# A change to a kernel

A Trainium2 kernel in raw Bass. Each change is traced through the code before it is run; then its result is given, and at the end why.

## The inputs

From the reference program:

~~~python
D_MODEL = 1024
BATCH = 1
SEQ = 256
DEPTH = 2
CTX_LEN = 256
GRID_W = 64
N_MOD = 9
D_FF = 2816
FFN_RES = 0.5
POOL_WIDTH = 256
POOL_WINDOWS = (2, 4, 8, 16)
POOL_GROUP = POOL_WIDTH // 4
DN_HEADS = 4
DN_DK = 64
DN_DV = 64
DN_CONV = 5
DN_CHUNK = 64
DN_QK = DN_HEADS * DN_DK
DN_VW = DN_HEADS * DN_DV
DN_CONV_CH = 2 * DN_QK + DN_VW
ATT_HEADS = 8
ATT_KV = 2
ATT_GROUP = ATT_HEADS // ATT_KV
ATT_HD = 64
ATT_BLOCK = 128
ROPE_BASE = 10000.0
N_BRANCH = 3
MIX_WIDTH = POOL_WIDTH + DN_VW + ATT_HEADS * ATT_HD
IN_SPLITS = (POOL_WIDTH, DN_CONV_CH, DN_VW, 4 * DN_HEADS,
             ATT_HEADS * ATT_HD, ATT_KV * ATT_HD, ATT_KV * ATT_HD, N_BRANCH * D_MODEL)
IN_COLS = POOL_WIDTH + DN_CONV_CH + DN_VW + 4 * DN_HEADS + ATT_HEADS * ATT_HD + 2 * ATT_KV * ATT_HD + N_BRANCH * D_MODEL
kernel_name = "hybrid_pool_deltanet_gqa_prefix_dit"
F32 = jnp.float32
_drawn_inputs = setup_inputs
def setup_inputs(seed: int = 0) -> dict:
    key = jax.random.key(seed)
    ks = iter(jax.random.split(key, 40))
    D = D_MODEL
    nrm = lambda shape, scale: jax.random.normal(next(ks), shape, F32) * scale
    gain = lambda shape: 1.0 + nrm(shape, 0.02)
    a_log = jnp.log(jax.random.uniform(next(ks), (DEPTH, 2, DN_HEADS), F32, 1.0, 16.0))
    dt = jnp.exp(jax.random.uniform(next(ks), (DEPTH, 2, DN_HEADS), F32, np.log(1e-3), np.log(1e-1)))
    dt_bias = dt + jnp.log(-jnp.expm1(-dt))
    w_branch = jnp.concatenate([nrm((DEPTH, POOL_WIDTH, D), POOL_WIDTH ** -0.5),
                                nrm((DEPTH, DN_VW, D), DN_VW ** -0.5),
                                nrm((DEPTH, ATT_HEADS * ATT_HD, D), (ATT_HEADS * ATT_HD) ** -0.5)], axis=1)
    return {
        "x": nrm((BATCH, SEQ, D), 1.0),
        "c": nrm((BATCH, D), 1.0),
        "ctx": nrm((BATCH, CTX_LEN, D), 1.0),
        "c_ctx": nrm((D,), 1.0),
        "w_ada": nrm((DEPTH, D, N_MOD * D), 0.5 * D ** -0.5),
        "b_ada": nrm((DEPTH, N_MOD * D), 0.02),
        "norm_ffn1": gain((DEPTH, D)),
        "w_ffn1_in": nrm((DEPTH, D, 2 * D_FF), D ** -0.5),
        "w_ffn1_out": nrm((DEPTH, D_FF, D), D_FF ** -0.5),
        "norm_mix": gain((DEPTH, D)),
        "w_in": nrm((DEPTH, D, IN_COLS), D ** -0.5),
        "pool_w": nrm((DEPTH, 4, POOL_GROUP, POOL_GROUP), POOL_GROUP ** -0.5),
        "pool_scale": gain((DEPTH, POOL_WIDTH)),
        "dn_conv": nrm((DEPTH, DN_CONV, DN_CONV_CH), DN_CONV ** -0.5),
        "dn_a_log": a_log,
        "dn_dt_bias": dt_bias,
        "dn_norm": gain((DEPTH, DN_DV)),
        "q_norm": gain((DEPTH, ATT_HD)),
        "k_norm": gain((DEPTH, ATT_HD)),
        "w_branch": w_branch,
        "w_out": nrm((DEPTH, D, D), D ** -0.5),
        "norm_ffn2": gain((DEPTH, D)),
        "w_ffn2_in": nrm((DEPTH, D, 2 * D_FF), D ** -0.5),
        "w_ffn2_out": nrm((DEPTH, D_FF, D), D_FF ** -0.5),
        "norm_final": gain((D,)),
    }
def setup_inputs(seed=0):
    import zlib
    import numpy as np
    out = dict(_drawn_inputs(seed))
    spreads = {}
    factors = {'norm_ffn1': 8.0,
     'norm_mix': 8.0,
     'pool_scale': 8.0,
     'dn_norm': 8.0,
     'q_norm': 8.0,
     'k_norm': 8.0,
     'norm_ffn2': 8.0,
     'norm_final': 2.794}
    for name, (base, spread) in spreads.items():
        noise = np.random.default_rng([zlib.crc32(name.encode()), seed]).standard_normal(out[name].shape)
        drawn = base * np.exp(spread * noise) if base else spread * noise
        out[name] = __import__('jax').numpy.asarray(drawn.astype(out[name].dtype))
    for name, factor in factors.items():
        out[name] = (out[name] * factor).astype(out[name].dtype)
    return out
~~~

## The kernel

This version passes the check below. Parts that the changes do not touch are left out, as marked.

~~~python
from contextlib import ExitStack
import numpy as np
import concourse.bass as bass
from concourse import mybir
F32 = mybir.dt.float32
F32R = mybir.dt.float32r
ACT = mybir.ActivationFunctionType
ALU = mybir.AluOpType
AXX = mybir.AxisListType.X
P = 128
D = 1024
KD = D // P
LAT, CTX = 256, 256
TOK = LAT + CTX
TT = TOK // P
# ... lines 16 to 21 left out
HD = 64
# ... lines 23 to 34 left out
FFN_STAGE = (0, 2, 3, 5)
# ... lines 36 to 41 left out
ADA_FIRST = 2 * KD
# ... lines 43 to 54 left out
N_GATE = 3 * KD
GATE_BLOCK, BRANCH_BLOCK = N_PROJ, N_PROJ + N_GATE
# ... lines 57 to 62 left out
PREP_POINTS = 4
# ... lines 64 to 86 left out
N_KEEP = 384
# ... lines 88 to 97 left out
def build_program(nc, a):
    with ExitStack() as ctx:
        def sb(name, shape, dt=F32, at=ctx):
            return at.enter_context(nc.sbuf_tensor(name, shape, dt))
        def sem(name):
            return ctx.enter_context(nc.semaphore(name))
# ... lines 104 to 112 left out
        h_hi = sb("h_hi", [P, KD, TOK], F32R)
        h_lo = sb("h_lo", [P, KD, TOK], F32R)
# ... lines 115 to 119 left out
        buf_a = sb("buf_a", [P, 2, TOK])
        buf_b = sb("buf_b", [P, 2, TOK])
        rms = sb("rms", [P, TOK])
        inv = sb("inv", [P, TOK])
        consts = sb("consts", [P, N_KEEP])
        with ExitStack() as s:
            c_wide = sb("c_wide", [P, 2, D], at=s)
        with ExitStack() as s:
            masks_r = sb("masks_r", [P, N_CONST - N_KEEP], F32R, at=s)
        ident_r = masks_r[:, C_IDR - N_KEEP:C_IDR - N_KEEP + P]
        masks = sb("masks", [P, N_CONST - N_KEEP])
        gate_sums = nc.dram_tensor("gate_sums", (DEPTH, N_GATE, P, TOK), F32, kind="Internal")
        ones = sb("ones", [P, P])
# ... lines 133 to 135 left out
        nfin = sb("nfin", [P, KD])
        c_in = sb("c_in", [P, KD, 2])
# ... lines 138 to 143 left out
        ident = consts[:, C_ID:C_ID + P]
        swap = consts[:, C_SWAP:C_SWAP + P]
        head_ones = consts[:, C_HEADS:C_HEADS + P]
        cos = masks[:, C_COS - N_KEEP:C_COS - N_KEEP + LAT]
        sin = masks[:, C_SIN - N_KEEP:C_SIN - N_KEEP + LAT]
        def tri(d):
            return masks[:, d * P:(d + 1) * P]
        low_mask = masks[:, C_LOW - N_KEEP:C_HALF - N_KEEP]
        def side_rows(z):
            return masks[:, C_HALF - N_KEEP + 2 + z:C_HALF - N_KEEP + 3 + z]
        def half_minus(h, z):
            return masks[:, C_HALF - N_KEEP + 4 + 2 * h + z:C_HALF - N_KEEP + 5 + 2 * h + z]
        def half_rows(h, r):
            return masks[r, C_HALF - N_KEEP + 2 + h:C_HALF - N_KEEP + 3 + h]
        def mask_never(d):
            return masks_r[:, C_MIN - N_KEEP + d * P:C_MIN - N_KEEP + (d + 1) * P].rearrange(
                "p (o n) -> p o n", o=1).to_broadcast([P, 4, P])
        def mask_level(i):
            return masks[:, C_LV - N_KEEP + i * P:C_LV - N_KEEP + (i + 1) * P].rearrange(
                "p (z o n) -> p z o n", z=2, o=1).to_broadcast([P, 2, 4, 64])
# ... lines 164 to 169 stand in the diff
        with ExitStack() as s:
            out_t = sb("out_t", [P, KD, LAT], at=s)
        mixer = ctx.enter_context(ExitStack())
# ... lines 173 to 177 left out
        v_nat = sb("v_nat", [P, TT, P], at=s)
        pool_nat = sb("pool_nat", [P, TT, 2 * P], at=s)
# ... lines 180 to 191 left out
        k_nat = sb("k_nat", [P, TT, 2 * P], at=s)
# ... lines 193 to 198 left out
        wT = sb("wT", [P, 2, TT, P], at=s)
        state = sb("state", [P, 2, 2, HD], at=s)
        vnew = sb("vnew", [P, 2, 2, HD], at=s)
        ba = sb("ba", [P, TT, 16], at=s)
        ba_rows = sb("ba_rows", [P, 16], at=s)
        beta = sb("beta", [P, TT, 8], at=s)
        beta_minus = sb("beta_minus", [P, TT, 8], at=s)
        gdt = sb("gdt", [P, TT, 8], at=s)
        g_abs = sb("g_abs", [P, TT, 8], at=s)
        g_log = sb("g_log", [P, TT, 8], at=s)
        neg_a = sb("neg_a", [P, 8], at=s)
        g_cum = sb("g_cum", [P, 2, TT, 4], at=s)
        g_exp = sb("g_exp", [P, 2, TT, 4], at=s)
        g_end = sb("g_end", [P, 2, TT, 4], at=s)
        g_state = sb("g_state", [P, 2, 2, TT], at=s)
        stat = sb("stat", [P, 2, 4], at=s)
        g_minus = sb("g_minus", [P, 2, TT, 4], at=s)
# ... lines 216 to 218 left out
        vd_nat = sb("vd_nat", [P, TT, 2 * P], at=s)
# ... lines 220 to 226 left out
        quads = [slice(q * QUAD, (q + 1) * QUAD) for q in range(P // QUAD)]
# ... lines 228 to 250 left out
            return um[:, 8 * d:8 * d + 8, :]
        eg_late = wT[:, :, :, :]
        ub = em[:, :, :, :].rearrange("p a q (b n) -> p (a q b) n", b=2)
# ... lines 254 to 259 stand in the diff
        s_raw = [sem(f"raw_loaded{i}") for i in range(RING)]
        s_ada = [sem(f"ada_loaded{i}") for i in range(2)]
        s_mixw = sem("mixer_small_loaded")
        s_bar = sem("ba_rows_loaded")
        s_pm = sem("pool_mats_loaded")
        s_out = sem("out_stored")
        s_set = sem("set_up")
# ... lines 267 to 272 left out
        s_mods = sem("mods_ready")
        s_hi = sem("w_hi_ready")
        s_lo = sem("w_lo_ready")
# ... lines 276 to 281 stand in the diff
        s_wide = sem("c_wide_loaded")
        s_wact = sem("c_wide_ready")
        s_mask = sem("masks_loaded")
        s_gst = [sem(f"gate_sums_stored{i}") for i in range(2)]
        s_gld = [sem(f"gate_sums_loaded{i}") for i in range(4)]
        s_x = sem("x_loaded")
        s_sum = sem("sum_ready")
        s_rt = sem("root_ready")
        s_inv = sem("inverse_root_ready")
        s_bc = sem("inverse_root_spread")
        s_t = sem("scaled_ready")
        s_hhi = sem("h_hi_ready")
        s_h = sem("h_ready")
        s_fin = sem("final_ready")
# ... lines 296 to 407 left out
        def part(s, p=0):
            return sum(NORM_PARTS[:s]) + p
        def part_cols(s, p, n):
            return slice(0, n) if NORM_PARTS[s] == 1 else (slice(LAT, TOK), slice(0, LAT))[p]
        def part_tiles(s, p, n):
            c = part_cols(s, p, n)
            return slice(c.start // P, c.stop // P)
        def norm_slot(k):
            return (buf_a, buf_b)[k % 2][:, k // 2 % 2, :]
# ... lines 417 to 432 left out
        def n_lat(l):
            return (TT, LAT // P)[l]
# ... lines 435 to 440 left out
        def scan_tile(d, t):
            return ((2, 3, 0, 1), (3, 2, 1, 0))[d][t]
        def mods_at(l, which):
# ... lines 444 to 453 stand in the diff
                sp.dma_start(raw[:, j, 0:cols], src).then_inc(s_raw[j], 16)
            def ffn(f):
                b0 = FFN_BASE[f]
# ... lines 457 to 461 left out
                with sp.Fori(1 if f == 0 else 0, KF // 2) as it:
                    up(it)
                with sp.Fori(0, KD) as i:
                    for j, (k0, k1) in enumerate(CHUNKS):
                        load(j, b0 + 2 * KF + 4 * i + j, a["w_down"][f, i, :, k0 * P:k1 * P], (k1 - k0) * P)
            def mix(l):
                b0, no = MIX_BASE[l], (TOK, LAT)[l]
                def store(g):
                    sp.wait_ge(gev.sem, gev.at(l, g + 1))
                    sp.dma_start(gate_sums[l, g, :, 0:no], ada[:, g % 2, 0:no]).then_inc(s_gst[g % 2], 16)
                def gates(i):
                    for j in range(2):
                        sp.wait_ge(s_gst[j], 16 * (N_GATE // 2 * l + (3 * i + 4 - j) // 2))
                    if i >= 4:
                        sp.wait_ge(mg.sem, mg.at(l, i - 3))
                    sp.dma_start(gate_in[:, i % 4, :, 0:no],
# ... lines 478 to 481 left out
                sp.wait_ge(*tile_ready(MIX_STAGE[l], KD - 1))
                sp.dma_start(ba_raw[:, :], a["w_ba"][l]).then_inc(s_mixw, 16)
                sp.dma_start(masks[:, :], a["consts"][:, N_KEEP:N_CONST]).then_inc(s_mask, 16)
                sp.dma_start(w_pool[:, :, :], a["w_pool"][l]).then_inc(s_pm, 16)
                sp.dma_start(ba_rows[:, :], a["ba_rows"][l]).then_inc(s_bar, 16)
                sp.wait_ge(s_pm, 32 * l + 16)
                sp.dma_start(pool_mats[:, :, :, :], a["pool_mats"]).then_inc(s_pm, 16)
                for n in range(RING, N_PROJ):
                    load(n % RING, b0 + n, a["w_proj"][l, n])
                for g in range(N_GATE + 4):
                    src = a["w_gate"][l, g] if g < N_GATE else a["w_merge"][l, g - N_GATE]
                    load(g % RING, b0 + GATE_BLOCK + g, src)
                    if g >= 4:
                        store(g - 4)
                sp.wait_ge(s_pe, b0 + BRANCH_BLOCK)
                for i in range(4):
                    gates(i)
                for m in range(4, 2 * KD):
                    src = a["w_merge"][l, m] if m < KD else a["w_out"][l, m - KD]
                    load(m % RING, b0 + BRANCH_BLOCK + m, src)
                    if 4 <= m - 2 < KD:
                        gates(m - 2)
            ffn(0)
            mix(0)
            ffn(1)
# ... lines 507 to 515 stand in the diff
            pool.memset(eps_col[:, :], EPS).then_inc(s_set, 1)
            pool.memset(one_col[:, :], 1.0).then_inc(s_set, 1)
            chain = [0]
            def link(ins):
# ... lines 520 to 522 left out
            def square(s, n, k):
                pool.wait_ge(*tile_ready(s, k))
                xk = x[:, k, 0:n]
                if k == 0:
                    link(pool.tensor_tensor(buf_a[:, 0, 0:n], xk, xk, ALU.mult))
                    return
                link(pool.tensor_tensor(buf_a[:, 1, 0:n], xk, xk, ALU.mult))
                ins = pool.tensor_tensor(buf_a[:, 0, 0:n], buf_a[:, 0, 0:n], buf_a[:, 1, 0:n], ALU.add)
                if s == 2 or k < KD - 2:
                    link(ins)
                else:
                    ins.then_inc(s_acc, NORM_PARTS[s])
            def squares(s, n):
                for k in range(SPLIT_OUT if s == 2 else KD - 1):
                    square(s, n, k)
                if s == 2:
                    for p in range(2):
                        c = part_cols(s, p, n)
                        for k in range(SPLIT_OUT, KD - 1):
                            if p:
                                pool.wait_ge(*tile_ready(s, k))
                            else:
                                pool.wait_ge(outc, k - SPLIT_OUT + 1)
                            link(pool.tensor_tensor(buf_a[:, 1, c], x[:, k, c], x[:, k, c], ALU.mult))
                            ins = pool.tensor_tensor(buf_a[:, 0, c], buf_a[:, 0, c], buf_a[:, 1, c], ALU.add)
                            if k < KD - 2:
                                link(ins)
                            else:
                                ins.then_inc(s_acc, 1)
# ... lines 552 to 556 left out
            def load_ada(r, wait=True):
                for j in range(2):
                    if wait:
                        pool.wait_ge(s_adu, 4 * r + 2 * j - 2)
                    pool.dma_start(ada[:, j, :], a["w_ada_t"][ADA_FIRST - KD + 2 * r + j]).then_inc(s_ada[j], 16)
            def mixer_pool(l):
                for w in range(2):
# ... lines 564 to 571 left out
                    for i in range(4 if l == 0 else 2):
                        pool.wait_ge(ega.sem, ega.at(l, decays(l, 4 * w + i)))
                        d, cols = i % 2, slice(i // 2 * 2 * P, (i // 2 + 1) * 2 * P)
                        for e in range(2):
                            r = slice(e * HD, (e + 1) * HD)
                            ins = pool.tensor_tensor(
                                q_dec[r, d, cols].rearrange("p (t n) -> p t n", t=2),
                                qkvT[r, w, cols].rearrange("p (t n) -> p t n", t=2),
# ... lines 580 to 587 left out
                    for d in range(2):
                        for e in range(2):
                            h = 2 * w + e
                            last = pool.tensor_tensor(
                                ke[:, 8 * d + e:8 * d + 8:2, :], k_nat[:, :, h * HD:(h + 1) * HD],
                                g_exp[:, d, :, h:h + 1].to_broadcast([P, TT, HD]), ALU.mult)
                    last.then_inc(keg.sem, 1)
                    for t in range(3):
# ... lines 596 to 601 left out
                        for d in range(2):
                            tt = scan_tile(d, t)
                            last = pool.tensor_tensor(
                                kd[:, t % 2, 2 * d:2 * d + 2, :],
                                k_nat[:, tt, 2 * w * HD:(2 * w + 2) * HD].rearrange("p (e n) -> p e n", e=2),
                                g_end[:, d, tt, 2 * w:2 * w + 2].rearrange("p (e o) -> p e o", o=1)
# ... lines 608 to 614 stand in the diff
            for k in range(KD):
                if k < KD - 2:
                    load_ada(KF + k)
# ... lines 618 to 620 left out
            squares(2, TOK)
# ... lines 622 to 624 left out
            squares(3, TOK)
            with pool.Fori(0, ADA_ROUNDS[2]) as r:
                load_ada(r + ADA_BASE[2])
            squares(4, TOK)
            mixer_pool(1)
            squares(5, LAT)
            squares(6, LAT)
        @block.scalar
        def _(act):
            chain = [0]
            def link(ins):
# ... lines 636 to 650 stand in the diff
                act.activation(c_wide[:, :, :], c_wide[:, :, :], ACT.Silu).then_inc(s_wact, 1)
            wide(0)
            def cast(j, cols=KD * P):
                return act.activation(w_hi[:, j % RING, 0:cols], raw[:, j, 0:cols], ACT.Copy)
            def landed(j, base, it=0):
                act.wait_ge(s_raw[j], 16 * (base // RING + 1) + 16 * it)
            def norm(s, l, which, n):
                def casts(lo, hi):
                    for j in range(lo, hi):
                        landed(j, STAGE_BASE[s])
                        cast(j).then_inc(s_hi, 1)
                if NORM_PARTS[s] == 2:
                    return split_norm(s, l, which)
# ... lines 664 to 685 stand in the diff
                        last = act.activation(buf_b[:, k % 2, cols], buf_a[:, k % 2, cols], ACT.Identity,
                                              bias=mod[:, l, 3 * which * KD + k, i:i + 1],
                                              scale=gain[:, l, which, k, i:i + 1])
                    link(last)
                    act.activation(h_hi[:, k, 0:n], buf_b[:, k % 2, 0:n], ACT.Copy).then_inc(s_hhi, 1)
                    if k == KD - 3 and s in FFN_STAGE:
                        casts(2, 4)
            def split_norm(s, l, which):
# ... lines 694 to 697 left out
                def last_square(p):
                    c = part_cols(s, p, TOK)
                    act.wait_ge(*(tile_ready(s, KD - 1) if p else context_ready(s)))
                    act.activation(buf_b[:, 1, c], x[:, KD - 1, c], ACT.Square).then_inc(s_sq, 1)
                def root(p):
                    t = part_tiles(s, p, TOK)
                    act.wait_ge(s_sum, part(s, p) + 1)
                    act.activation(rms[:, t], ps[:, 6 + p, t], ACT.Sqrt, bias=eps_col[:, 0:1],
                                   scale=1.0 / D).then_inc(s_rt, 1)
                def shift(p, k):
                    c = part_cols(s, p, TOK)
                    act.wait_ge(s_t, KD * part(s, p) + k + 1)
                    chain[0] += 1
                    shifted[k] = chain[0]
                    act.activation(norm_slot(k)[:, c], norm_slot(k)[:, c], ACT.Identity,
                                   bias=mod[:, l, 3 * which * KD + k, 1 - p:2 - p],
                                   scale=gain[:, l, which, k, 1 - p:2 - p]).then_inc(s_act, 1)
                def upper(p, k):
                    c = part_cols(s, p, TOK)
                    act.wait_ge(s_act, shifted[k])
                    act.activation(h_hi[:, k, c], norm_slot(k)[:, c], ACT.Copy).then_inc(s_hhi, 1)
                last_square(0)
                root(0)
                act.wait_ge(s_mods, mods_at(l, which))
# ... lines 722 to 741 left out
            def ffn(f):
                n = n_tok(f)
                b0, p0 = FFN_BASE[f], f * KF
                def finish(q, j):
                    def silu():
                        act.wait_ge(s_pe, b0 + 2 * q + 1)
                        act.activation(buf_a[:, j, 0:n], ps[:, 2 * j, 0:n], ACT.Silu).then_inc(s_silu, 1)
                    def upper():
                        act.wait_ge(s_mul, p0 + q + 1)
                        act.activation(a_hi[:, q, 0:n], buf_b[:, j, 0:n], ACT.Copy).then_inc(s_ahi, 1)
# ... lines 752 to 782 left out
            def mixer_act(l):
# ... lines 784 to 821 left out
                def square(i, first):
                    src, n = norm_in(i)
                    if i - first >= 2:
                        act.wait_ge(hsum.sem, hsum.at(l, i - 1))
                    act.activation(buf_a[:, i % 2, 0:n], src, ACT.Square).then_inc(hsq.sem, 1)
                def roots(lo, hi):
# ... lines 828 to 833 left out
                    act.activation(rms[:, plain:end], ps[:, bank, plain:end], ACT.Sqrt, bias=eps_col[:, 0:1],
                                   scale=1.0 / HD).then_inc(hrt.sem, 1)
# ... lines 836 to 920 left out
                for j in range(4):
                    act.wait_ge(ntp.sem, ntp.at(l, j + 1))
                    dst = (k_nat, vd_nat)[j // 2]
                    act.activation(dst[:, :, (j % 2) * P:(j % 2 + 1) * P],
                                   ps[:, j % 2, :].rearrange("p (t n) -> p t n", t=TT), ACT.Copy).then_inc(nte.sem, 1)
# ... lines 926 to 954 left out
                for w in range(2):
# ... lines 956 to 973 left out
                    late = gates_finished(l, delta_point(l, w, PREP_POINTS))
# ... lines 975 to 1020 left out
                for i in range(KD):
# ... lines 1022 to 1025 left out
                    act.activation(a_hi[:, i, 0:no], buf_b[:, 0, 0:no], ACT.Copy).then_inc(mhi.sem, 1)
# ... lines 1027 to 1042 left out
        def _(vec):
            chain = [0]
            def link(ins):
                chain[0] += 1
# ... lines 1047 to 1053 stand in the diff
                    src = mod_ps[:, 0:KD, :]
                    t1 = KD
                    vec.wait_ge(s_adv, 2 * KD)
                    vec.tensor_tensor(
                        mod[:, 0, KD:2 * KD, :], scale_first[:, :, :],
                        vecs[:, 0, KD:2 * KD].rearrange("p (t o) -> p t o", o=1).to_broadcast([P, KD, 2]), ALU.add)
                else:
                    r0 = (ADA * l + t0 - ADA_FIRST) // 2
                    src = mod_rest[:, r0:r0 + (t1 - t0) // 2, :].rearrange("p r (t s) -> p (r t) s", s=2)
                link(vec.tensor_tensor(
                    mod[:, l, t0:t1, :], src,
                    vecs[:, l, t0:t1].rearrange("p (t o) -> p t o", o=1).to_broadcast([P, t1 - t0, 2]), ALU.add))
                for which in range(3):
                    if g0 <= 3 * which + 2 < g1 and which != 1:
                        gate = mod[:, l, (3 * which + 2) * KD:(3 * which + 3) * KD, :]
                        link(vec.tensor_scalar(gate, gate, 0.5, None, ALU.mult))
                    if not g0 <= 3 * which + 1 < g1:
                        continue
                    g = V_N1 + which * KD
                    link(vec.scalar_tensor_tensor(
                        gain[:, l, which, :, :], mod[:, l, (3 * which + 1) * KD:(3 * which + 2) * KD, :], 1.0,
# ... lines 1075 to 1108 stand in the diff
                    c = part_cols(s, p, TOK)
                    return vec.scalar_tensor_tensor(x[:, k, c], ps[:, bank, c],
                                                    mod[:, l, (3 * which + 2) * KD + k, 1 - p:2 - p],
                                                    x[:, k, c], ALU.mult, ALU.add)
# ... lines 1113 to 1128 left out
                def inverse(p):
                    t = part_tiles(s, p, TOK)
                    vec.wait_ge(s_rt, part(s, p) + 1)
                    vec.reciprocal(inv[:, t], rms[:, t]).then_inc(s_inv, 1)
                def scaled(p, k):
                    c = part_cols(s, p, TOK)
                    if k == 0:
                        vec.wait_ge(s_bc, part(s, p) + 1)
                    if k >= 4:
                        vec.wait_ge(s_h, KD * part(s, p) + k - 3)
                    vec.tensor_tensor(norm_slot(k)[:, c], x[:, k, c], ps[:, 6 + p, c], ALU.mult).then_inc(s_t, 1)
                def rest(p, k):
                    c = part_cols(s, p, TOK)
                    vec.wait_ge(s_hhi, KD * part(s, p) + k + 1)
                    vec.tensor_tensor(h_lo[:, k, c], norm_slot(k)[:, c], h_hi[:, k, c].bitcast(F32),
                                      ALU.subtract).then_inc(s_h, 1)
# ... lines 1145 to 1177 left out
            def lower(j, b, cols=KD * P):
                vec.wait_ge(s_hi, b + 1)
                vec.tensor_tensor(w_lo[:, j % RING, 0:cols], raw[:, j, 0:cols],
                                  w_hi[:, j % RING, 0:cols].bitcast(F32), ALU.subtract).then_inc(s_lo, 1)
# ... lines 1182 to 1187 left out
            def ffn(f):
                n, l, which = n_tok(f), f // 2, 2 * (f % 2)
# ... lines 1190 to 1195 left out
                def hidden_lower(q, j):
                    vec.wait_ge(s_ahi, p0 + q + 1)
                    vec.tensor_tensor(a_lo[:, q, 0:n], buf_b[:, j, 0:n], a_hi[:, q, 0:n].bitcast(F32),
                                      ALU.subtract).then_inc(s_alo, 1)
# ... lines 1200 to 1251 left out
                def turn(it, j, r=None):
# ... lines 1253 to 1256 left out
                    add_to_x(i - 1, 5 - j, n, l, which).then_inc(s_down, 1)
# ... lines 1258 to 1273 left out
                add_to_x(KD - 1, 5, n, l, which).then_inc(s_down, 1)
            def mixer_vec(l):
# ... lines 1276 to 1279 left out
                vec.tensor_tensor(ba_lo[:, :], ba_raw[:, :], ba_hi[:, :].bitcast(F32),
                                  ALU.subtract).then_inc(bal.sem, 1)
                def convolve(j):
# ... lines 1283 to 1287 left out
                    for i in range(TAPS):
                        c = V_CONV + TAPS * QKV_TILES[j] + i
                        w = vecs[:, l, c:c + 1]
                        src = pre[:, j % 2, 0:half, i:i + LAT]
# ... lines 1292 to 1295 left out
                        else:
                            vec.scalar_tensor_tensor(dst, src, w, dst, ALU.mult, ALU.add).then_inc(cnv.sem, 1)
# ... lines 1298 to 1300 left out
                for n in range(N_PROJ + 3):
                    if n >= RING:
                        lower(n % RING, b0 + n)
                    if n == 8:
# ... lines 1305 to 1309 left out
                        vec.tensor_tensor(gdt[:, :, :], ba[:, :, 8:16],
                                          ba_rows[:, 0:8].rearrange("p (o n) -> p o n", o=1)
                                          .to_broadcast([P, TT, 8]), ALU.add).then_inc(gab.sem, 1)
# ... lines 1313 to 1327 left out
                def inverse_roots(part):
                    vec.wait_ge(hrt.sem, hrt.at(l, part + 1))
                    end = root_cols(l, (8, 10)[part]) + 2 * norm_tok(l, (8, 10)[part]) // P
                    vec.reciprocal(inv[:, 0:end], rms[:, 0:end]).then_inc(hin.sem, 1)
                def rope(i):
# ... lines 1333 to 1339 left out
                    vec.tensor_tensor(dst, rms[:, 0:LAT], rms[:, LAT:TOK], ALU.add).then_inc(rop.sem, 1)
# ... lines 1341 to 1371 left out
                for n in range(N + 2):
# ... lines 1373 to 1381 left out
                    if n >= 2:
                        m = n - 2
                        rows, t, cols = head_of(m)
                        vec.wait_ge(att.sem, att.at(l, m + 1))
                        vec.tensor_copy(y[rows, 4 + t, cols], ps[rows, 4 + m % 2, 0:P]).then_inc(ate.sem, 1)
                    if n < N:
                        gates(head_point(l, n))
                def sub_blocks(w):
# ... lines 1390 to 1404 left out
                    for j in range(1, SUB - 1):
# ... lines 1406 to 1408 left out
                        part = sub_part[:, 0:size[1] * j].rearrange("p (i c) -> p i c", c=j)
# ... lines 1410 to 1437 left out
                def scores_of(w, i):
                    d, h = i % 2, i // 2
                    cols = slice(2 * h * P, 2 * (h + 1) * P)
# ... lines 1441 to 1477 left out
                def y_lower(j):
                    k = Y_ORDER[j]
                    vec.wait_ge(yhi.sem, yhi.at(l, j + 1))
                    vec.tensor_tensor(a_lo[:, KD + k, 0:no], y[:, k, 0:no], a_hi[:, KD + k, 0:no].bitcast(F32),
                                      ALU.subtract).then_inc(ylo.sem, 1)
                for w in range(2):
# ... lines 1484 to 1495 left out
                    late = [GATE_BLOCK + g + 3 for g in gates_finished(l, delta_point(l, w, PREP_POINTS))]
                    assert len(late) <= 3
                    for i, b in enumerate(LEVELS):
# ... lines 1499 to 1502 left out
                        for h in range(2):
# ... lines 1504 to 1507 left out
                            vec.tensor_tensor(t, t, v, ALU.subtract).then_inc(tup.sem, 1)
# ... lines 1509 to 1518 left out
                    for t in range(4):
# ... lines 1520 to 1544 left out
                        if l == 0 or t >= 2:
                            vec.wait_ge(op.sem, op.at(l, outputs(l, w, t)))
                            for d in range(2):
                                tt = scan_tile(d, t)
                                dst = oT[:, w, tt * P:(tt + 1) * P]
                                src = ps[:, 5, d * P:(d + 1) * P]
# ... lines 1551 to 1576 left out
                for i in range(KD):
# ... lines 1578 to 1581 left out
                    link(vec.tensor_tensor(rms[:, 0:no], g[:, 0], g[:, 1], ALU.add))
                    vec.tensor_tensor(buf_b[:, 0, 0:no], rms[:, 0:no], g[:, 2], ALU.add).then_inc(mg.sem, 1)
                    lower((i + 3) % RING, bm + i + 3)
                    vec.wait_ge(mhi.sem, mhi.at(l, i + 1))
                    vec.tensor_tensor(a_lo[:, i, 0:no], buf_b[:, 0, 0:no], a_hi[:, i, 0:no].bitcast(F32),
                                      ALU.subtract).then_inc(mlo.sem, 1)
# ... lines 1588 to 1591 left out
                    if i + 3 < KD:
                        lower((i + 3) % RING, bo + i + 3)
            vec.wait_ge(s_wact, 1)
# ... lines 1595 to 1600 stand in the diff
                    vec.tensor_tensor_reduce(ps[:, 4:6, :].rearrange("p b n -> p (b n)"), ada_first[:, KD + t, :],
                                             c_wide[:, i, :], 1.0, 0.0, ALU.mult, ALU.add,
                                             scale_first[:, t, i:i + 1]).then_inc(s_adv, 1)
# ... lines 1604 to 1611 left out
            norm(4, TOK)
            mixer_vec(1)
            norm(5, LAT)
            ffn(3)
# ... lines 1616 to 1626 stand in the diff
                ins.then_inc(s_adad, 1)
            def turn_shifts():
                pe.wait_ge(s_adr, 1)
                for t in range(KD):
                    m, c = divmod(t * P, TOK)
                    ins = pe.transpose(mod_ps[:, t, :], ada_rows[0:2, m, c:c + P], ident[0:2, 0:2])
                ins.then_inc(s_adt, 1)
# ... lines 1634 to 1651 stand in the diff
                    ins = pe.matmul(ps[:, 6, t * P:(t + 1) * P], inv[:, t:t + 1].to_broadcast([P, P]), ident,
                                    start=True, stop=True)
# ... lines 1654 to 1661 stand in the diff
                    ins = pe.matmul(ps[:, 6 + p, t:t + 1], buf_b[:, 1, cols], ones[:, 0:1], start=False, stop=True)
                ins.then_inc(s_sum, 1)
            def part_spread(s, p):
                t = part_tiles(s, p, TOK)
                pe.wait_ge(s_inv, part(s, p) + 1)
                for t in range(t.start, t.stop):
                    ins = pe.matmul(ps[:, 6 + p, t * P:(t + 1) * P], inv[:, t:t + 1].to_broadcast([P, P]), ident,
                                    start=True, stop=True)
                ins.then_inc(s_bc, 1)
            def products(out, rows_hi, rows_lo, j, k, i, n, first, last):
                wh, wl = w_hi[:, j % RING, k * P:(k + 1) * P], w_lo[:, j % RING, k * P:(k + 1) * P]
                c = n if isinstance(n, slice) else slice(0, n)
# ... lines 1674 to 1676 left out
            def dense(j, b, bank, n, hi=h_hi, lo=h_lo, at=0):
# ... lines 1678 to 1681 left out
            def first_four(s, b):
                lag = 3
                for p in range(2):
                    c = part_cols(s, p, TOK)
                    def product(m, k):
                        return products(ps[:, m, c], h_hi, h_lo, m, k, k, c, k == 0, k == KD - 1)
                    pe.wait_ge(s_lo, b + 1)
                    for k in range(KD + lag):
                        if k < KD:
                            pe.wait_ge(s_h, KD * part(s, p) + k + 1)
# ... lines 1692 to 1712 left out
            def first_two(s, b, n):
                pe.wait_ge(s_lo, b + 2)
                for k in range(KD):
                    pe.wait_ge(s_h, KD * part(s) + k + 1)
# ... lines 1717 to 1781 left out
            def mixer_pe(l):
# ... lines 1783 to 1840 left out
                def rotate(i):
# ... lines 1842 to 1844 left out
                    src = kT[:, 0:LAT] if i == 4 else y[:, i - 1, 0:LAT]
                    pe.matmul(ps[:, 2 + i % 2, 0:LAT], swap, src, start=True, stop=True).then_inc(swp.sem, 1)
# ... lines 1847 to 1887 left out
                def scores(n):
                    rows, t, cols = head_of(n)
# ... lines 1890 to 1925 left out
                for j in range(4):
                    src = qkvT[:, 2 + j, :]
# ... lines 1928 to 1942 left out
                for w in range(2):
# ... lines 1944 to 1953 left out
                    def never(i):
# ... lines 1955 to 1957 left out
                        pe.matmul(ps[:, 2 + i % 2, :].rearrange("p (q n) -> p q n", q=4), ident_r, mask_never(d), start=False, stop=True,
                                  skip_group_check=True).then_inc(nev.sem, 1)
# ... lines 1960 to 1964 left out
                    for t in (0, 2):
                        for q in range(4):
                            r = slice((q % 2) * HD, (q % 2 + 1) * HD)
                            cols = slice((t + q // 2) * P, (t + q // 2 + 1) * P)
# ... lines 1969 to 2139 left out
def constants():
# ... lines 2141 to 2165 left out
    inv = (np.float32(10000.0) ** (-np.arange(n_freq, dtype=np.float32) / np.float32(n_freq))).astype(np.float32)
# ... lines 2167 to 2177 left out
def lay_out(v):
# ... lines 2179 to 2196 left out
    proj, bas, gate, merge, outs, vec, pw, rows = [], [], [], [], [], [], [], []
    for l in range(DEPTH):
# ... lines 2199 to 2210 left out
        cols = [chan(v["b_ada"][l][None])[:, 0], chan(v["norm_ffn1"][l][None])[:, 0],
# ... lines 2212 to 2236 left out
~~~

## The check

Each version is built for the chip and then run in the instruction-level simulator with its race detector on. The run must end, and the outputs must be finite and agree with the reference within bounds. A version can fail by a data race, a semaphore race, a deadlock, NaN or inf, wrong values, a read of memory that it has not written, or a refusal by the build. The simulator fills memory that was never written with NaN and refuses most reads of bytes that still belong to an earlier tile.

## Change 1, to the kernel above

~~~diff
--- before.py
+++ after.py
@@ -164,6 +164,7 @@
         with ExitStack() as s:
             ada_first = sb("ada_first", [P, ADA_FIRST, KD * P], at=s)
             ada_rows = sb("ada_rows", [P, 2, TOK], at=s)
+            first_sq = sb("first_sq", [P, KD, TOK], at=s)
         with ExitStack() as s:
             a_hi = sb("a_hi", [P, KF, TOK], F32R, at=s)
             a_lo = sb("a_lo", [P, KF, TOK], F32R, at=s)
@@ -254,6 +255,7 @@
         kd = eg[:, :, :, :].rearrange("p a q n -> p a (q n)")[:, :, 0:4 * HD].rearrange("p a (q n) -> p a q n", q=4)
         ps = ctx.enter_context(nc.psum_tensor("ps", [P, 8, 512], F32))
         mod_ps = ps[:, 7, 0:2 * DEPTH * ADA].rearrange("p (t s) -> p t s", s=2)
+        s_cin = sem("condition_loaded")
         s_const = sem("const_loaded")
         s_gain = sem("final_gain_loaded")
         s_first = [sem(f"ada_first_loaded{i}") for i in range(4)]
@@ -276,6 +278,7 @@
         s_pe = sem("blocks_done")
         s_acc = sem("squares_summed")
         s_sq = sem("last_square_ready")
+        s_fsq = sem("first_squares_ready")
         s_half = sem("last_down_context_half")
         s_addc = sem("last_down_context_added")
         s_adu = sem("ada_used")
@@ -444,10 +447,16 @@
             return ((1, 3, 3), (4, 5, 5))[l][which]
         @block.sync
         def _(sp):
-            for i in (0, 2, 1, 3):
-                t, q = i * ADA_FIRST // 4, ADA_FIRST // 4
-                src = a["w_ada"][t:t + q] if i < 2 else a["w_ada_t"][t - KD:t - KD + q]
-                sp.dma_start(ada_first[:, t:t + q, :], src.rearrange("t p n -> p t n")).then_inc(s_first[i], 16)
+            def load_first(i, t, n):
+                src = a["w_ada"][t:t + n] if i < 2 else a["w_ada_t"][t - KD:t - KD + n]
+                sp.dma_start(ada_first[:, t:t + n, :], src.rearrange("t p n -> p t n")).then_inc(s_first[i], 16)
+            q = ADA_FIRST // 4
+            load_first(0, 0, q)
+            load_first(2, 2 * q, q)
+            sp.dma_start(x[:, :, :], a["xT"]).then_inc(s_x, 16)
+            for m in range(2):
+                for i in (3, 1):
+                    load_first(i, i * q + m * q // 2, q // 2)
             def load(j, b, src, cols=KD * P, wait=True):
                 if wait:
                     sp.wait_ge(s_pe, b - RING + 1)
@@ -507,9 +516,10 @@
             ffn(2)
             mix(1)
             ffn(3)
-            sp.wait_ge(s_fin, KD)
-            sp.dma_start(a["out"], out_t[:, :, :]).then_inc(s_out, 16)
-            sp.wait_ge(s_out, 16)
+            for k in range(0, KD, 2):
+                sp.wait_ge(s_fin, k + 2)
+                sp.dma_start(a["out"][:, k:k + 2, :], out_t[:, k:k + 2, :]).then_inc(s_out, 16)
+            sp.wait_ge(s_out, 16 * (KD // 2))
         @block.gpsimd
         def _(pool):
             pool.memset(ones[:, :], 1.0).then_inc(s_set, 1)
@@ -608,7 +618,6 @@
                                 .to_broadcast([P, 2, HD]), ALU.mult)
                         last.then_inc(kds.sem, 1)
             load_c(0)
-            squares(0, TOK)
             load_ada(0, wait=False)
             with pool.Fori(1, KF) as r:
                 load_ada(r)
@@ -636,15 +645,12 @@
                 chain[0] += 1
                 ins.then_inc(s_act, 1)
                 act.wait_ge(s_act, chain[0])
-            act.dma_start(x[:, :, :], a["xT"]).then_inc(s_x, 16)
-            act.dma_start(c_in[:, :, :], a["cT"]).then_inc(s_const, 16)
-            act.wait_ge(s_const, 16)
+            act.dma_start(c_in[:, :, :], a["cT"]).then_inc(s_cin, 16)
+            act.dma_start(consts[:, :], a["consts"][:, 0:N_KEEP]).then_inc(s_const, 16)
             act.dma_start(vecs[:, :, :], a["vecs"]).then_inc(s_const, 16)
             act.dma_start(nfin[:, :], a["norm_final"]).then_inc(s_gain, 16)
-            act.wait_ge(s_const, 32)
-            act.dma_start(consts[:, :], a["consts"][:, 0:N_KEEP]).then_inc(s_const, 16)
+            act.wait_ge(s_cin, 16)
             act.activation(c_act[:, :, :], c_in[:, :, :], ACT.Silu).then_inc(s_cact, 1)
-            act.wait_ge(s_gain, 16)
             act.wait_ge(s_set, 3)
             def wide(f):
                 act.wait_ge(s_wide, 16 * (f + 1))
@@ -664,22 +670,23 @@
                 if 0 < s < 6:
                     casts(0, 2)
                 act.wait_ge(*tile_ready(s, KD - 1))
-                act.activation(buf_b[:, 1, 0:n], x[:, KD - 1, 0:n], ACT.Square).then_inc(s_sq, 1)
+                if s == 0:
+                    for k in range(KD):
+                        act.activation(first_sq[:, k, :], x[:, k, :], ACT.Square).then_inc(s_fsq, 1)
+                else:
+                    act.activation(buf_b[:, 1, 0:n], x[:, KD - 1, 0:n], ACT.Square).then_inc(s_sq, 1)
                 act.wait_ge(s_sum, part(s) + 1)
                 act.activation(rms[:, 0:n // P], ps[:, 6, 0:n // P], ACT.Sqrt, bias=eps_col[:, 0:1],
                                scale=1.0 / D).then_inc(s_rt, 1)
                 if s == 0:
+                    casts(0, 2)
                     act.wait_ge(s_adad, 1)
                     act.activation(ada_rows[0:2, :, :], ps[0:2, 2:4, :], ACT.Copy).then_inc(s_adr, 1)
-                    casts(0, 2)
-                if which < 3:
-                    act.wait_ge(s_mods, mods_at(l, which))
+                if which == 3:
+                    return
+                act.wait_ge(s_mods, mods_at(l, which))
                 for k in range(KD):
                     act.wait_ge(s_t, KD * part(s) + k + 1)
-                    if which == 3:
-                        act.activation(out_t[:, k, :], buf_a[:, k % 2, 0:n], ACT.Identity,
-                                       scale=nfin[:, k:k + 1]).then_inc(s_fin, 1)
-                        continue
                     if k >= 2:
                         act.wait_ge(s_h, KD * part(s) + k - 1)
                     for i, cols in halves(n):
@@ -1047,7 +1054,7 @@
                 ins.then_inc(s_vec, 1)
                 vec.wait_ge(s_vec, chain[0])
             def modulations(l, g0, g1):
-                vec.wait_ge(s_const, 48)
+                vec.wait_ge(s_const, 32)
                 t0, t1 = g0 * KD, g1 * KD
                 if g0 == 0 and l == 0:
                     vec.wait_ge(s_adt, 1)
@@ -1075,34 +1082,41 @@
                         vecs[:, l, g:g + KD].rearrange("p (t o) -> p t o", o=1).to_broadcast([P, KD, 2]),
                         ALU.add, ALU.mult))
                 vec.engine_nop().then_inc(s_mods, 1)
+            def inverse_root(s, n):
+                vec.wait_ge(s_rt, part(s) + 1)
+                vec.reciprocal(inv[:, 0:n // P], rms[:, 0:n // P]).then_inc(s_inv, 1)
             def norm(s, n, final=False):
                 def lowers(lo, hi):
                     for j in range(lo, hi):
                         lower(j, STAGE_BASE[s] + j)
                 if NORM_PARTS[s] == 2:
                     return split_norm(s)
-                if 0 < s < 6:
+                if s < 6:
                     lowers(0, 2)
-                vec.wait_ge(s_rt, part(s) + 1)
-                vec.reciprocal(inv[:, 0:n // P], rms[:, 0:n // P]).then_inc(s_inv, 1)
-                if s == 0:
+                if s:
+                    inverse_root(s, n)
+                else:
                     modulations(0, 0, 2)
-                    lowers(0, 2)
                 vec.wait_ge(s_bc, part(s) + 1)
+                if final:
+                    vec.wait_ge(s_gain, 16)
+                    for k in range(KD):
+                        vec.scalar_tensor_tensor(out_t[:, k, :], x[:, k, 0:n], nfin[:, k:k + 1], ps[:, 6, 0:n],
+                                                 ALU.mult, ALU.mult).then_inc(s_fin, 1)
+                    return
                 def scaled(k):
                     if k >= 2:
-                        vec.wait_ge(s_fin if final else s_hhi, (0 if final else KD * part(s)) + k - 1)
+                        vec.wait_ge(s_hhi, KD * part(s) + k - 1)
                     vec.tensor_tensor(buf_a[:, k % 2, 0:n], x[:, k, 0:n], ps[:, 6, 0:n], ALU.mult).then_inc(s_t, 1)
                 scaled(0)
                 for k in range(KD):
                     if k + 1 < KD:
                         scaled(k + 1)
-                    if not final:
-                        vec.wait_ge(s_hhi, KD * part(s) + k + 1)
-                        vec.tensor_tensor(h_lo[:, k, 0:n], buf_b[:, k % 2, 0:n], h_hi[:, k, 0:n].bitcast(F32),
-                                          ALU.subtract).then_inc(s_h, 1)
-                        if k == KD - 3 and s in FFN_STAGE:
-                            lowers(2, 4)
+                    vec.wait_ge(s_hhi, KD * part(s) + k + 1)
+                    vec.tensor_tensor(h_lo[:, k, 0:n], buf_b[:, k % 2, 0:n], h_hi[:, k, 0:n].bitcast(F32),
+                                      ALU.subtract).then_inc(s_h, 1)
+                    if k == KD - 3 and s in FFN_STAGE:
+                        lowers(2, 4)
             def split_norm(s):
                 l = s // 4
                 def add_last(p, k, bank, which):
@@ -1595,6 +1609,10 @@
             for t in range(KD):
                 if t % (KD // 2) == 0:
                     vec.wait_ge(s_first[2 + t // (KD // 2)], 16)
+                if t == 3 * KD // 4:
+                    vec.wait_ge(s_first[3], 32)
+                if t == KD - 1:
+                    inverse_root(0, TOK)
                 for i in range(2):
                     if t or i:
                         vec.wait_ge(s_adv, 2 * t + i)
@@ -1616,11 +1634,23 @@
             norm(6, LAT, final=True)
         @block.tensor
         def _(pe):
+            def first_sums():
+                pe.wait_ge(s_set, 3)
+                for k in range(KD):
+                    pe.wait_ge(s_fsq, k + 1)
+                    for t in range(TT):
+                        ins = pe.matmul(ps[:, 6, t:t + 1], first_sq[:, k, t * P:(t + 1) * P], ones[:, 0:1],
+                                        start=k == 0 and t == 0, stop=k == KD - 1, skip_group_check=True)
+                ins.then_inc(s_sum, 1)
             def first_shifts():
                 pe.wait_ge(s_cact, 1)
                 for k in range(KD):
+                    if k == KD // 2:
+                        first_sums()
                     if k % (ADA_FIRST // 4) == 0:
                         pe.wait_ge(s_first[k // (ADA_FIRST // 4)], 16)
+                    if k == 3 * KD // 4:
+                        pe.wait_ge(s_first[1], 32)
                     for m in range(2):
                         ins = pe.matmul(ps[0:2, 2 + m, :], c_act[:, k, :], ada_first[:, k, m * TOK:(m + 1) * TOK],
                                         start=(k == 0), stop=(k == KD - 1))
@@ -1634,18 +1664,18 @@
             def norm(s, n):
                 if s == 0:
                     first_shifts()
-                    pe.wait_ge(s_set, 3)
-                    pe.wait_ge(s_const, 48)
+                    pe.wait_ge(s_const, 32)
                 if NORM_PARTS[s] == 2:
                     return
-                pe.wait_ge(s_acc, part(s) + 1)
-                pe.wait_ge(s_sq, part(s) + 1)
-                for t in range(n // P):
-                    cols = slice(t * P, (t + 1) * P)
-                    pe.matmul(ps[:, 6, t:t + 1], buf_a[:, 0, cols], ones[:, 0:1], start=True, stop=False)
-                    ins = pe.matmul(ps[:, 6, t:t + 1], buf_b[:, 1, cols], ones[:, 0:1], start=False, stop=True)
-                ins.then_inc(s_sum, 1)
-                if s == 0:
+                if s:
+                    pe.wait_ge(s_acc, part(s))
+                    pe.wait_ge(s_sq, part(s))
+                    for t in range(n // P):
+                        cols = slice(t * P, (t + 1) * P)
+                        pe.matmul(ps[:, 6, t:t + 1], buf_a[:, 0, cols], ones[:, 0:1], start=True, stop=False)
+                        ins = pe.matmul(ps[:, 6, t:t + 1], buf_b[:, 1, cols], ones[:, 0:1], start=False, stop=True)
+                    ins.then_inc(s_sum, 1)
+                else:
                     turn_shifts()
                 pe.wait_ge(s_inv, part(s) + 1)
                 for t in range(n // P):
@@ -1654,8 +1684,8 @@
                 ins.then_inc(s_bc, 1)
             def part_sums(s, p):
                 t = part_tiles(s, p, TOK)
-                pe.wait_ge(s_acc, part(s, p) + 1)
-                pe.wait_ge(s_sq, part(s, p) + 1)
+                pe.wait_ge(s_acc, part(s, p))
+                pe.wait_ge(s_sq, part(s, p))
                 for t in range(t.start, t.stop):
                     cols = slice(t * P, (t + 1) * P)
                     pe.matmul(ps[:, 6 + p, t:t + 1], buf_a[:, 0, cols], ones[:, 0:1], start=True, stop=False)
~~~

### Trace

1. The hunks in diff order.
- Allocation: `first_sq` [P, 8, 512] F32 joins `ada_first` and `ada_rows`.
- Semaphores: `s_cin` and `s_fsq` are added.
- sync: `ada_first` is loaded in six DMAs on `s_first[0..3]`, and x moves here on `s_x`. The output goes in four DMAs on `s_out`.
- gpsimd: `squares(0, TOK)` is removed.
- scalar: `c_in` moves to `s_cin`, and the waits between the `s_const` loads go. Norm 0 writes eight squares to `first_sq`, `casts(0, 2)` moves earlier, and the final scaling is removed.
- vector: `modulations` waits for `s_const` at 32. `inverse_root(0)` runs inside the scale loop, with new waits on `s_first[3]`. The final norm writes `out_t` directly.
- tensor: `first_sums` enters the middle of `first_shifts`, with a new wait on `s_first[1]`. The waits on `s_acc` and `s_sq` drop by one.

2. Space. `ada_first` is 16*1024*4 = 65536 bytes, `ada_rows` 4096 and `first_sq` 16384, 86016 in all. The sibling block holds `a_hi` and `a_lo`. `KF` tiles of 2048 bytes with D_FF = 2816 give KF = 22, so 45056 each, 90112 in all. The scoped blocks share a base, so 86016 stays under the existing peak. `first_sq` therefore lies over `a_lo`, which is first written in ffn(0), after PE has produced the norm-0 spread that follows its last read of `first_sq`. Closed.

3. The loads of `ada_first`, by hand, with q = 4.
- `load_first(0, 0, 4)` writes tiles 0..3, `s_first[0]` += 16.
- `load_first(2, 8, 4)` writes tiles 8..11, `s_first[2]` += 16.
- m = 0: `load_first(3, 12, 2)` writes tiles 12, 13, and `load_first(1, 4, 2)` tiles 4, 5.
- m = 1: `load_first(3, 14, 2)` writes tiles 14, 15, and `load_first(1, 6, 2)` tiles 6, 7.
All sixteen tiles are covered once. Sources for i = 3 are `w_ada_t[4:6]` and `[6:8]`, which is right. Totals on `s_first[1]` and `s_first[3]` are 32 each, so no wait starves.

4. Who waits at the half count? The vector engine at t = 4 runs `vec.wait_ge(s_first[2 + t // (KD // 2)], 16)`, that is `s_first[3]` at 16, and then reads `ada_first[:, 12, :]`. At t = 6 it waits for 32. PE at k = 4 waits for `s_first[1]` at 16 and reads tile 4, and at k = 6 it waits for 32. Is 16 met only by the first half? The sync queue issues both halves with no wait between them: the m loop contains only `load_first` calls, and nothing before `load` waits. Both DMAs can thus be in flight on one semaphore.

5. Does queue order rescue step 4? The Trainium skill's page "DMA: Bandwidth & Descriptors" says that each DMA's 16 units come from engines finishing independently, and that when two DMAs in flight share a semaphore an intermediate threshold can be filled by the later one's early completions. The strongly ordered increment only covers one SDMA engine. With engine 0 through both halves (2 units), engine 1 through neither (0) and the other fourteen through one (14), the count is 16 while engine 1's share of tiles 12 and 13 is missing. The wait for 16 can be met by different increments, and the same holds for `s_first[1]`. This is a real fault.

6. Are other shared semaphores used the same way? `s_const` now receives `consts` and `vecs` unordered, but its readers are `vec.wait_ge(s_const, 32)` and `pe.wait_ge(s_const, 32)`, the full total. `s_out` has four increments and one wait at 64, also full. `c_in` has its own `s_cin`. The old code ordered its loads where an intermediate threshold was waited on, by `act.wait_ge(s_const, 16)` before the next issue, and `sp.wait_ge(s_pm, 32 * l + 16)` still does so for `w_pool` and `pool_mats`. Only `s_first[1]` and `s_first[3]` have a partial wait with a second DMA in flight.

7. Norm-0 squares and sums. Scalar writes `first_sq[:, k, :]` with `s_fsq` += 1 for k = 0..7, and PE waits for k + 1. `ones` is covered by `s_set` at 3. PE writes `ps[:, 6, t:t+1]`; the start flag is set only at k = 0, t = 0. It clears bank 6's bits, so t = 1..3 at k = 0 overwrite and k = 1..7 add. The open groups of `first_shifts` are in banks 2 and 3, so the clear does not touch them. Values are right.

8. Is there a cycle? PE at k = 4 needs eight `s_fsq`. Scalar gets there after `c_act`, `s_set`, `wide(0)` and x, none of which needs PE's second half. Scalar then takes `s_sum`, writes `rms` and `s_rt`, does casts, and waits for `s_adad`, which PE gives after k = 7. Vector at t = 7 waits for `s_rt`, already reachable, and then needs `s_hi` from the casts, which come before `s_adad`. PE's `turn_shifts` needs `s_adr`, and its spread needs `s_inv` from t = 7. No cycle appears. The spread rewrites bank 6 only after `s_inv`, which follows scalar's read through `s_rt`.

9. Removed counts. `s_acc` and `s_sq` lose one increment each at s = 0, and part(1) = 1, so norm 1 first waits for 1, and its producer's first increment makes `s_sq` 1 and `s_acc` 2. `part_sums` drops likewise. gpsimd's `chain` is counted as the code is built, so removing squares(0) keeps it consistent. Any use in the omitted lines of the split norm is not visible.

10. Final norm. `scalar_tensor_tensor` reads x and `nfin` in SBUF and `ps[:, 6]` in PSUM, a single PSUM tensor input, and writes SBUF. `s_gain` at 16 covers `nfin`. `s_bc` orders the writes of `out_t` after PE's earlier reads of the overlapping `a_hi`. The product x * gain * inverse root is unchanged. Stores wait for `s_fin` at 2, 4, 6 and 8, each raised by the writer. Closed.

11. Weighing. Space, sums, the final norm and the wait graph hold. The half-count waits on `s_first[3]` and `s_first[1]` do not identify which DMA landed, whatever order the run happens to show. The stale read of tile 4 or 12 is a consequence of the same fault. A detector that checks which increments may satisfy a wait should report it near the start. The remaining doubt is whether it treats DMAs of one queue as ordered. The forecast is a semaphore race on the doubly loaded `s_first` entries.

Verdict before the run: it fails with a semaphore race (chance of passing: 14 in 100).

### Result

The version failed with a semaphore race.

~~~text
SemaphoreRace: DVE (I-3365) waits for semaphore $106 ada_first_loaded3 >= 16, which can be met by SP (I-55) (incremented it to 16) and also by SP (I-57) (incremented it to 32): on hardware the wait may pass after either.
~~~

## Trying a fix

Step 5 found this fault: SP (I-55) and SP (I-57) are the two `load_first(3, ...)` halves, and DVE (I-3365) is the wait on `s_first[3]` at 16. `s_first[1]` has the same slip on PE. Each second half needs its own semaphore, which adds no wait between the loads.

~~~diff
--- before.py
+++ after.py
@@ -259,5 +259,5 @@
         s_const = sem("const_loaded")
         s_gain = sem("final_gain_loaded")
-        s_first = [sem(f"ada_first_loaded{i}") for i in range(4)]
+        s_first = [sem(f"ada_first_loaded{i}") for i in range(6)]
         s_raw = [sem(f"raw_loaded{i}") for i in range(RING)]
         s_ada = [sem(f"ada_loaded{i}") for i in range(2)]
@@ -449,5 +449,5 @@
         def _(sp):
             def load_first(i, t, n):
-                src = a["w_ada"][t:t + n] if i < 2 else a["w_ada_t"][t - KD:t - KD + n]
+                src = a["w_ada"][t:t + n] if t < KD else a["w_ada_t"][t - KD:t - KD + n]
                 sp.dma_start(ada_first[:, t:t + n, :], src.rearrange("t p n -> p t n")).then_inc(s_first[i], 16)
             q = ADA_FIRST // 4
@@ -457,5 +457,5 @@
             for m in range(2):
                 for i in (3, 1):
-                    load_first(i, i * q + m * q // 2, q // 2)
+                    load_first(4 + i // 2 if m else i, i * q + m * q // 2, q // 2)
             def load(j, b, src, cols=KD * P, wait=True):
                 if wait:
@@ -1611,5 +1611,5 @@
                     vec.wait_ge(s_first[2 + t // (KD // 2)], 16)
                 if t == 3 * KD // 4:
-                    vec.wait_ge(s_first[3], 32)
+                    vec.wait_ge(s_first[5], 16)
                 if t == KD - 1:
                     inverse_root(0, TOK)
@@ -1651,5 +1651,5 @@
                         pe.wait_ge(s_first[k // (ADA_FIRST // 4)], 16)
                     if k == 3 * KD // 4:
-                        pe.wait_ge(s_first[1], 32)
+                        pe.wait_ge(s_first[4], 16)
                     for m in range(2):
                         ins = pe.matmul(ps[0:2, 2 + m, :], c_act[:, k, :], ada_first[:, k, m * TOK:(m + 1) * TOK],
~~~

Each of the six loads now raises its own semaphore once, to 16, and every wait asks for that full count. Tiles 6, 7 use entry 4 and tiles 14, 15 entry 5. Choosing the source by `t < KD` selects the same slices as before. Two more semaphores are taken, likely within the 256 on the core, of which some are reserved. SBUF is unchanged. The main risk is a second fault hidden by this early one, in the moved norm or its left-out lines. Chance of passing: 84 in 100.

The patched version passed the check.

The run confirms that the version with six semaphores passes. It does not test the `s_first[4]` hunk alone, and the patched version was not run on a chip. The patch cures the fault and adds no wait between the loads; its price is two more semaphores. A wait by SP for 16 before each second half would also serve, but would give up the overlap of the two halves.

## Why change 1 failed

The rule is in the Trainium skill's page "DMA: Bandwidth & Descriptors": up to 16 engines finish independently, so two DMAs in flight need separate semaphores where a wait asks for less than their total. Before the change each entry of `s_first` had one DMA, so 16 was its full count. On a chip the failing version could read a tile that has partly not landed; the skill page reports stale reads of this kind on trn2.

The trace in hindsight. Steps 4 and 5 decided it, and they hold: the half-count waits and the example 2 + 0 + 14 = 16. The result settles the doubt in step 11: the checker does not take the two DMAs of one queue as ordered here. The pass also agrees with steps 2 and 7 to 10 in the simulator. Step 2 took its block layout partly from left-out lines, and step 9 left the omitted part of the split norm open. Sharing on `s_first[1]`, which the message did not report, is gone from the patched version too.

To carry over. When one load is split into several DMAs, list for each semaphore the DMAs that can be in flight together. Where a wait asks for less than their full total, give each DMA its own semaphore, or let the issuer wait for the earlier one's full count before it issues the later one.
